# A change to a kernel

A Trainium2 kernel in raw Bass. Each change is traced through the code before it is run; then its result is given, and at the end why.

## The inputs

From the reference program:

~~~python
D_MODEL = 1024
BATCH = 1
SEQ = 256
DEPTH = 2
HEAD_DIM = 64
ATT_HEADS = D_MODEL // HEAD_DIM
ATT_WIDTH = ATT_HEADS * HEAD_DIM
ROT_DIM = HEAD_DIM // 4
ROPE_THETA = 500000.0
DILATED_PATTERNS = ((128, 1), (512, 4), (2048, 16))
MAX_REACH = 2048
Q_BLOCK = 128
SSM_WIDTH = D_MODEL // 2
SSM_GROUP = 16
SSM_GROUPS = SSM_WIDTH // SSM_GROUP
SSM_STATE = 64
POOL_WIDTH = 2 * D_MODEL
POOL_WINDOWS = (2, 4, 8, 16)
POOL_GROUP = POOL_WIDTH // len(POOL_WINDOWS)
EVEN_IN = 4 * ATT_WIDTH + 2 * SSM_WIDTH
EVEN_OUT = ATT_WIDTH + SSM_WIDTH
ODD_IN = 2 * POOL_WIDTH
N_EVEN = (DEPTH + 1) // 2
N_ODD = DEPTH // 2
RMS_EPS = 1e-6
RET_HEAD_DIM = 128
RET_WIDTH = D_MODEL // 2
RET_HEADS = RET_WIDTH // RET_HEAD_DIM
HGRN_HEAD_DIM = 128
HGRN_WIDTH = D_MODEL - RET_WIDTH
HGRN_HEADS = HGRN_WIDTH // HGRN_HEAD_DIM
MIX_WIDTH = RET_WIDTH + HGRN_WIDTH
IN_WIDTHS = [RET_WIDTH] * 4 + [HGRN_WIDTH] * 5
IN_COLS = sum(IN_WIDTHS)
RET_CHUNK = 128
HGRN_CHUNK = 64
ROPE_BASE = 10000.0
def setup_inputs(seed=0):
    out = dict(first_inputs(seed))
    for name, value in second_inputs(seed + 1).items():
        if name != "x":
            out[name + "_2"] = value
    return out
def setup_inputs(seed=0):
    import zlib
    import numpy as np
    out = dict(_drawn_inputs(seed))
    spreads = {}
    factors = {'ssm_a_re': 8.0,
     'ssm_glu_b': 5.917,
     'norm1_g_2': 2.822,
     'ret_norm_g_2': 6.363,
     'hgrn_norm_g_2': 6.573,
     'lower_bounds_2': 8.0,
     'norm2_g_2': 4.292,
     'final_norm_g_2': 2.832}
    for name, (base, spread) in spreads.items():
        noise = np.random.default_rng([zlib.crc32(name.encode()), seed]).standard_normal(out[name].shape)
        drawn = base * np.exp(spread * noise) if base else spread * noise
        out[name] = __import__('jax').numpy.asarray(drawn.astype(out[name].dtype))
    for name, factor in factors.items():
        out[name] = (out[name] * factor).astype(out[name].dtype)
    return out
~~~

## The kernel

This version passes the check below. Parts that the changes do not touch are left out, as marked.

~~~python
from contextlib import ExitStack
import math
import numpy as np
import concourse.bass as bass
from concourse import mybir
F32 = mybir.dt.float32
F32R = mybir.dt.float32r
U8 = mybir.dt.uint8
ALU = mybir.AluOpType
ACT = mybir.ActivationFunctionType
X = mybir.AxisListType.X
P = 128
S = 256
D = 1024
NT = S // P
DC = D // P
HEADS, HD = 16, 64
# ... lines 18 to 21 left out
SB = S // SL
WINDOWS = (2, 4, 8, 16)
POOL_W = 2048
RH, RD = 4, 128
LEVELS = 8
NE, CAP, FF = 16, 32, 1024
# ... lines 28 to 33 left out
MASKED = -1e30
# ... lines 35 to 52 left out
def constants():
# ... lines 54 to 58 left out
    mult = (d <= 128).astype(float) + ((d % 4 == 0) & (d <= 512)) + ((d % 16 == 0) & (d <= 2048))
# ... lines 60 to 78 left out
    for w, win in enumerate(WINDOWS):
        m = ((d >= 0) & (d < win)) / np.minimum(i + 1.0, win) - (d == 0)
        mt = m.T
# ... lines 82 to 88 left out
    masks[:, 0] = a == b
    for l in range(1, LEVELS):
        h = 1 << (l - 1)
        masks[:, l] = (a // (2 * h) == b // (2 * h)) & (a // h != b // h)
# ... lines 93 to 99 stand in the diff
    def go(self, ins):
        self.n += 1
        ins.then_inc(self.sem, 1)
    def settle(self):
        self.eng.wait_ge(self.sem, self.n)
    def link(self, ins):
        self.go(ins)
        self.settle()
def build(nc, a, out):
    with ExitStack() as ctx:
        def sb(name, shape, dt=F32):
            return ctx.enter_context(nc.sbuf_tensor(name, shape, dt))
        def sem(name):
            return ctx.enter_context(nc.semaphore(name))
        WORK = 17920
        shared = [("ring", [P, RING, SLOT]), ("xs", [P, NT, D]), ("xT", [P, DC, S]), ("work", [P, WORK])]
        with ExitStack() as names:
            ring, xs, xT, work = [names.enter_context(nc.sbuf_tensor(n, shape, F32)) for n, shape in shared]
        ring_r, xs_r, xT_r, work_r = [sb(n + "_parts", shape, F32R) for n, shape in shared]
# ... lines 119 to 125 left out
        DP = [ctx.enter_context(nc.psum_tensor(f"dense{i}", [P, 2, 512], F32)) for i in range(2)]
        WB = [ctx.enter_context(nc.psum_tensor(f"bank{i}", [P, 512], F32)) for i in range(4)]
# ... lines 128 to 133 left out
        ident = cn("ident")
        def area(at, pattern, **sizes):
            n = 1
            for v in sizes.values():
                n *= v
            assert at + n <= WORK, (at, n)
            return work[:, at:at + n].rearrange(pattern, **sizes)
        q_tok = area(0, "p (i n) -> p i n", i=NT, n=D)
        k_tok = area(2048, "p (i n) -> p i n", i=NT, n=D)
        v_tok = area(4096, "p (i n) -> p i n", i=NT, n=D)
        gaT = area(6144, "p (c s) -> p c s", c=8, s=S)
        uT = area(8192, "p (c s) -> p c s", c=4, s=S)
# ... lines 146 to 152 stand in the diff
        cs = area(6144, "p (f n) -> p f n", f=2, n=SSM_TILES * SB)
        u_steps = area(8192, "p (c i b) -> p c i b", c=4, i=SL, b=SB)
        u_blocks = area(9216, "p (t b) -> p t b", t=SSM_TILES, b=SB)
        y_blocks = u_blocks
# ... lines 157 to 161 left out
        bmat = xs[:, 0, :].rearrange("p (t f m) -> p t f m", f=2, t=SSM_TILES)
        cmat = xs[:, 1, :].rearrange("p (f t m) -> p f t m", f=2, t=SSM_TILES)
        within = [xs[:, 1, P * t:P * t + P] for t in range(8)] + [area(16896 + P * t, "p (n) -> p n", n=P) for t in range(8)]
# ... lines 165 to 167 left out
        by_re = area(16896, "p (f t m) -> p f t m", f=2, t=SSM_TILES, m=32)
        by_im = row[:].rearrange("p (f t m) -> p f t m", f=2, t=SSM_TILES)
        steps = row[:].rearrange("p (t b) -> p t b", t=SSM_TILES)
        eps = sb("eps", [P, 1])
# ... lines 172 to 187 stand in the diff
        gT = area(4096, "p (c s) -> p c s", c=16, s=S)
        poolm = area(12288, "p (w n) -> p w n", w=4, n=3 * P)
        part = lambda at: work_r[:, at:at + 4096].rearrange("p (c s) -> p c s", c=16)
        mix_hi, mix_lo = part(8192), part(13824)
        g_hi, g_lo = part(0), part(4096)
        x_lo = xs_r[:].rearrange("p i (c s) -> p c i s", c=DC)
# ... lines 194 to 199 left out
        x_lo2 = work_r[:, 4096:6144].rearrange("p (c i s) -> p c i s", c=DC, i=NT)
# ... lines 201 to 208 left out
        kdiag = xs[:, 0, :].rearrange("p (h s) -> p h s", h=RH)
        kmix = [xs[:, 0, :], xs[:, 1, :]]
# ... lines 211 to 272 left out
        for u in range(len(units)):
            extra = [(u - m) % WHEEL - 2 for m in MOE if 0 <= u - m < 6 * NE and 2 <= (u - m) % WHEEL < 2 + EXTRA]
            two = u in SPLIT and 2 * units[u][1] * units[u][2] > SLOT
            place.append(None if extra else len(user))
            high_place.append(None if extra else place[u] + two)
            slot_no.append(RING + extra[0] if extra else place[u] % RING)
# ... lines 279 to 285 stand in the diff
            return sum(4 if v in QUARTERED else 1 for v in SPLIT if v <= u)
        def free_at(t):
            return user[t - RING] + 1 if t >= RING else None
        def slot_of(u, parts=None):
            _, k, n = units[u]
            of = lambda mem, t, at=0: mem[:, t % RING, at:at + k * n].rearrange("p (k n) -> p k n", k=k)
# ... lines 292 to 318 left out
        dense_out = sem("dense_out")
        eps_set = sem("eps_set")
        gated = sem("gated")
        pv_done = sem("pv_done")
# ... lines 323 to 349 left out
        sc_ps = sem("sc_ps")
        sc_max = sem("sc_max")
        sc_exp = sem("sc_exp")
# ... lines 353 to 359 stand in the diff
        masks_set = sem("masks_set")
        router_in = sem("router_in")
        decay_in = sem("decay_in")
# ... lines 363 to 408 left out
        def _(sp):
# ... lines 410 to 413 left out
            def load(u):
                src, k, n = units[u]
                if place[u] >= RING:
                    sp.wait_ge(unit_done, free_at(place[u]))
                sp.dma_start(slot_of(u), src).then_inc(landed[place[u] % RING], 16)
            for u in range(FIRST2[0]):
                load(u)
            for l in range(2):
# ... lines 422 to 425 left out
                def load_moe(e, j, turn=None):
# ... lines 427 to 437 left out
                    if j < 4:
                        src = halves[j % 2][bass.ds(e, 1), :, 4 * (j // 2):4 * (j // 2) + 4, :]
                        src, dst = src.rearrange("o p k n -> (o p) k n"), slot_mem(s).rearrange("p (k n) -> p k n", k=4)
                    else:
                        src = down[bass.ds(e, 1), :, 2 * (j - 4):2 * (j - 4) + 2, :, :]
                        src = src.rearrange("o p q b n -> (o p) q (b n)")
                        dst = slot_mem(s).rearrange("p (q n) -> p q n", q=2)
                    sp.dma_start(dst, src).then_inc(landed[s], 16)
# ... lines 446 to 453 left out
            sp.dma_start(out.rearrange("(i p) n -> p i n", p=P), xs[:]).then_inc(out_sent, 16)
            sp.wait_ge(out_sent, 16)
        @block.gpsimd
        def _(gp):
            own = Chain(gp, pool_own)
            g = nc.gpsimd
            gp.wait_ge(x_in, 16)
            gp.dma_start(b_rows, a["ssm_b"].rearrange("p (c f n) -> p c f n", c=4, f=2)).then_inc(bmat_in, 16)
# ... lines 462 to 465 left out
            gp.wait_ge(xt_ps, 4)
            gp.dma_start(cmat, a["ssm_c"].rearrange("p (f t m) -> p f t m", f=2, t=SSM_TILES)).then_inc(cmat_in, 16)
            gp.wait_ge(small_in, 32)
            gp.wait_ge(phi_ready, 1)
            for c in range(4):
# ... lines 471 to 477 left out
                g.tensor_tensor(angle, angle, whole, ALU.subtract).then_inc(frac_ready, 1)
                gp.wait_ge(frac_ready, c + 1)
            for w, t in enumerate((q_tok, k_tok)):
                gp.wait_ge(dense_out, 3 + 2 * w)
                hv = t.rearrange("p i (h c) -> p i h c", c=HD)
                for i in range(NT):
                    x1, x2 = hv[:, i, :, 0:8], hv[:, i, :, 8:16]
                    cc = cn("rope_c").rearrange("p (i c) -> p i c", i=NT)[:, i:i + 1, :].to_broadcast([P, HEADS, 8])
                    ss = cn("rope_s").rearrange("p (i c) -> p i c", i=NT)[:, i:i + 1, :].to_broadcast([P, HEADS, 8])
# ... lines 487 to 491 left out
                    g.tensor_tensor(x1, t4[0], t4[1], ALU.subtract).then_inc(rope_done, 1)
                    g.tensor_tensor(x2, t4[2], t4[3], ALU.add).then_inc(rope_done, 1)
                    gp.wait_ge(rope_done, 4 * w + 2 * i + 2)
            def high_part(u):
                gp.wait_ge(landed[slot_no[u]], 16 * count_in[u])
                gp.wait_ge(unit_done, free_at(high_place[u]))
                g.tensor_copy(slot_of(u, True)[0], slot_of(u)).then_inc(pool_hi_done, 1)
            gp.wait_ge(x_hi_done, 1)
            g.tensor_tensor(x0_lo, xT[:].rearrange("p c (i s) -> p c i s", i=NT),
                            x0_hi.bitcast(F32).rearrange("p c (i s) -> p c i s", i=NT), ALU.subtract).then_inc(x_lo_done, 1)
            gp.wait_ge(ssm_done, 1)
# ... lines 503 to 511 stand in the diff
            gp.wait_ge(x_ready, 4)
            n_rot = 0
            for l in range(2):
                for w, t in enumerate((rq_tok, rk_tok)):
                    gp.wait_ge(dense_out, 26 + 11 * l + 7 + w)
                    hv = t.rearrange("p i (h c) -> p i h c", c=RD)
                    for i in range(NT):
                        x1, x2 = hv[:, i, :, 0:64], hv[:, i, :, 64:128]
                        cc = cn("rot_c").rearrange("p (i c) -> p i c", i=NT)[:, i:i + 1, :].to_broadcast([P, RH, 64])
                        ss = cn("rot_s").rearrange("p (i c) -> p i c", i=NT)[:, i:i + 1, :].to_broadcast([P, RH, 64])
# ... lines 522 to 526 left out
                        g.tensor_tensor(x1, t4[0], t4[1], ALU.subtract).then_inc(rot_done, 1)
                        g.tensor_tensor(x2, t4[2], t4[3], ALU.add).then_inc(rot_done, 1)
                        n_rot += 2
                        gp.wait_ge(rot_done, n_rot)
                gp.wait_ge(sel_ready, l + 1)
                with gp.Fori(0, NE) as e:
                    gp.wait_ge(csel_sb, e + (NE * l + 1))
                    gp.wait_ge(gt_ps, e + ((NE + 1) * l + 1))
                    for i in range(NT):
                        g.tensor_tensor(wsel[:, i], csel[:, i:i + 1, :].to_broadcast([P, 4, CAP]),
                                        aff[:, i, bass.ds(e, 1)].unsqueeze(2).to_broadcast([P, 4, CAP]),
                                        ALU.mult).then_inc(wsel_sb, 1)
            gp.wait_ge(rot_done, n_rot)
            gp.dma_start(row[:], a["final_norm_g_2"].rearrange("(o n) -> o n", o=1).partition_broadcast(P)).then_inc(row_in, 16)
        @block.scalar
        def _(act):
# ... lines 543 to 550 left out
            def rms(i, src):
                own.link(s.activation(xs[:, i, :], src, ACT.Square, accum_out=ssq[:, i:i + 1]))
                s.activation(std[:, i:i + 1], ssq[:, i:i + 1], ACT.Sqrt, scale=1.0 / D, bias=eps[:]).then_inc(std_ready, 1)
# ... lines 554 to 563 left out
            def tok_out(u, dst, lo, scale=1.0, d=None):
                act.wait_ge(unit_done, u + 1)
                s.activation(dst[:, :, lo:lo + 512], DP[u % 2 if d is None else d][:], ACT.Copy, scale=scale).then_inc(dense_out, 1)
            def t_out(u, dst, c0, func=ACT.Copy, d=None):
                act.wait_ge(unit_done, u + 1)
                s.activation(dst[:, c0:c0 + 4, :], DP[u % 2 if d is None else d][:].rearrange("p b (c s) -> p (b c) s", c=2),
                             func).then_inc(dense_out, 1)
# ... lines 571 to 576 left out
            s.activation(small[:, 1, :], vc("log_dt"), ACT.Exp).then_inc(tiny, 1)
# ... lines 578 to 580 left out
            s.activation(small[:, 5, :], small[:, 4, :], ACT.Exp).then_inc(tiny, 1)
# ... lines 582 to 584 left out
            s.activation(small[:, 8:10, :], small[:, 8:10, :], ACT.Sin, scale=TURN).then_inc(tiny, 1)
# ... lines 586 to 588 left out
            def sincos(c):
                act.wait_ge(frac_ready, c + 1)
                angle = cs[:, :, 4 * SB * c:4 * SB * (c + 1)]
                s.activation(angle, angle, ACT.Sin, scale=TURN).then_inc(cs_ready, 1)
# ... lines 593 to 596 left out
            def bpow_transposed(k):
                act.wait_ge(bt_ps, k + 1)
                both = bass.AP(tensor=cs.tensor, offset=B_AT + 2 * k * P, ap=[[WORK, P], [2048, 2], [P, 2], [1, P]])
                s.activation(both, WB[2 + k % 2][:].rearrange("p (f t n) -> p f t n", f=2, t=2), ACT.Copy).then_inc(bt_sb, 1)
            def gelu(c):
                act.wait_ge(y_ps, c + 1)
                s.activation(y_blocks[:, 4 * c:4 * c + 4, :], WB[2 + c % 2][:, 0:S].rearrange("p (t b) -> p t b", t=4),
                             ACT.Gelu_apprx_tanh).then_inc(yb_sb, 1)
            def tokens_out(i):
# ... lines 606 to 617 stand in the diff
                    act.wait_ge(unit_done, free_at(high_place[u]))
                s.activation(slot_of(u, True)[0], slot_of(u), ACT.Copy).then_inc(hi_done, 1)
            act.wait_ge(unit_done, 1)
            s.activation(u_steps, DP[0][:].rearrange("p z (c b i) -> p (z c) i b", c=2, i=SL), ACT.Copy).then_inc(dense_out, 1)
# ... lines 622 to 628 left out
            tok_out(1, q_tok, 0, HD ** -0.5)
            tok_out(2, q_tok, 512, HD ** -0.5)
# ... lines 631 to 636 left out
            high_part(9)
            tok_out(5, v_tok, 0)
            high_part(10)
            tok_out(6, v_tok, 512)
            for b in range(8):
                act.wait_ge(qk_ps, b + 1)
                dst = (qT if b < 4 else kT)[:, 2 * (b % 4):2 * (b % 4) + 2, :]
# ... lines 644 to 662 stand in the diff
            for g in range(4):
                high_part(16 + g)
                tok_out(14 + g, u_tok, 512 * g)
                for b in range(2):
# ... lines 667 to 669 left out
            for g in range(4):
                high_part(20 + g)
                t_out(18 + g, gT, 4 * g, ACT.Silu)
            for g, more in enumerate(((24, 25), (26,), (27,), ())):
                for u in more:
                    high_part(u)
                act.wait_ge(gated, 4 * (g + 1))
                s.activation(g_hi[:, 4 * g:4 * g + 4, :], gT[:, 4 * g:4 * g + 4, :], ACT.Copy).then_inc(g_hi_done, 1)
            high_part(28)
            high_part(29)
            high_part(30)
# ... lines 681 to 683 left out
            s.activation(lbt[:, 2, :], lbt[:, 0, :], ACT.Sigmoid, scale=-1.0).then_inc(lb_sig, 1)
            for l in range(2):
# ... lines 686 to 691 left out
                for d in range(2):
# ... lines 693 to 695 left out
                    s.activation(decays[:, 1 - d], z, ACT.Sigmoid).then_inc(dense_out, 1)
                    s.activation(k2[:, d], z, ACT.Sigmoid, scale=-1.0).then_inc(dense_out, 1)
# ... lines 698 to 719 left out
                for j in range(NT):
                    own.link(s.activation(rtmp[:], WB[2 + j][:], ACT.Square, scale=RD ** -0.5,
                                          accum_out=stat[:, 0, j:j + 1]))
                s.activation(stat[:, 1, 0:2], stat[:, 0, 0:2], ACT.Sqrt, scale=1.0 / 512, bias=eps[:]).then_inc(head_std, 1)
# ... lines 724 to 734 left out
                for j in range(NT):
                    for h in range(RH):
                        own.link(s.activation(rtmp[:, 0:P], WB[2 + j][:, h * P:(h + 1) * P], ACT.Square,
                                              accum_out=stat[:, 2, 4 * j + h:4 * j + h + 1]))
                t_out(u + 8, rgT, 0, ACT.Silu, d=0)
                s.activation(stat[:, 3, :], stat[:, 2, :], ACT.Sqrt, scale=1.0 / RD, bias=eps[:]).then_inc(head_std, 1)
# ... lines 741 to 746 left out
                for i in range(NT):
                    s.activation(affe[:, i, :], WB[0][:, NE * i:NE * i + NE], ACT.Exp, scale=rstd[:, i:i + 1],
                                 bias=stat[:, 5, i:i + 1], accum_out=stat[:, 6, i:i + 1]).then_inc(lg_exp, 1)
                with act.Fori(0, NE) as e:
                    act.wait_ge(unit_done, e * 6 + (MOE[l] + 4))
                    s.activation(sgate, WB[0][:, 0:256], ACT.Silu).then_inc(sg_sb, 1)
# ... lines 753 to 761 left out
        def _(dve):
# ... lines 763 to 771 left out
            def normalise(i):
                inverse(i)
                ts(xs[:, i, :], x[:, i, :], rstd[:, i:i + 1], None, ALU.mult).then_inc(xs_ready, 1)
            def gain_out(i, name, low=None):
                for half in range(2):
# ... lines 777 to 779 left out
                    if low is not None:
# ... lines 781 to 785 left out
                        tt(low[:, c, i, :], full, hi.bitcast(F32), ALU.subtract).then_inc(xT_ready, 1)
# ... lines 787 to 789 left out
            def norm_between(k, name):
                dve.wait_ge(row_in, 16 * k)
                for i in range(NT):
                    inverse(i)
                    stt(xs[:, i, :], DP[i][:].rearrange("p b n -> p (b n)"), rstd[:, i:i + 1], row[:], ALU.mult,
                        ALU.mult).then_inc(dense_out, 1)
                    dve.wait_ge(dense_out, {1: 14, 2: 24}[k] + i + 1)
                    tt(x[:, i, :], x[:, i, :], xs[:, i, :], ALU.add).then_inc(x_ready, 1)
# ... lines 798 to 824 left out
            tt(sm(9), sm(0), sm(11), ALU.subtract).then_inc(tiny_v, 1)
# ... lines 826 to 872 left out
            tt(steps, sm(2).unsqueeze(2).to_broadcast([P, SSM_TILES, SB]),
               cn("not_first").unsqueeze(1).to_broadcast([P, SSM_TILES, SB]), ALU.mult).then_inc(dve_own, 1)
            own.n += 1
            dve.wait_ge(skip_in, 16 * SL)
            for t in range(SSM_TILES):
                dve.wait_ge(within_ps, t // 4 + 1)
                stt(within[t], ident, skip[:, 4 * (t % 4) + t // 4:4 * (t % 4) + t // 4 + 1], WB[2 + t // 4 % 2][:, P * (t % 4):P * (t % 4) + P], ALU.mult,
                    ALU.add).then_inc(within_sb, 1)
            own.settle()
            for c in range(4):
                here = slice(4 * SB * c, 4 * SB * (c + 1))
                cosb = cs[:, 0:1, here].to_broadcast([P, 2, 4 * SB])
                sinb = cs[:, 1:2, here].to_broadcast([P, 2, 4 * SB])
# ... lines 886 to 895 left out
                own.go(tt(by_cos[:, 0, :], st[:, 0, :], by_sin[:, 1, :], ALU.add))
                own.link(tt(by_cos[:, 1, :], st[:, 1, :], by_sin[:, 0, :], ALU.subtract))
                r = steps[:, 4 * c:4 * c + 4, :].rearrange("p t b -> p (t b)")
                for f in range(2):
                    own.go(v.tensor_tensor_scan(st[:, f, :], r, by_cos[:, f, :], 0.0, ALU.mult, ALU.add))
                own.settle()
                own.go(tt(by_cos, st, cosb, ALU.mult))
                own.link(tt(by_sin, st, sinb, ALU.mult))
# ... lines 904 to 917 stand in the diff
                else:
                    dve.wait_ge(hi_done, SCALAR_HIGH.index(u) + 1)
                hi, lo = slot_of(u, True)
                if quarter is None:
                    tt(lo, slot_of(u), hi.bitcast(F32), ALU.subtract).then_inc(lo_done, 1)
                    return
                k = slice(units[u][1] * quarter // 4, units[u][1] * (quarter + 1) // 4)
                tt(lo[:, k], slot_of(u)[:, k], hi[:, k].bitcast(F32), ALU.subtract).then_inc(lo_done, 1)
# ... lines 926 to 963 stand in the diff
            for g in range(4):
                low_part(16 + g)
                for b in range(2):
                    n = 2 * g + b
                    dve.wait_ge(mix_sb, n + 1)
                    c = slice(2 * n, 2 * n + 2)
                    tt(mix_lo[:, c, :], WB[n % 4][:].rearrange("p (c s) -> p c s", c=2), mix_hi[:, c, :].bitcast(F32),
                       ALU.subtract).then_inc(mix_lo_done, 1)
            for g in range(4):
                low_part(20 + g)
            for g, more in enumerate(((24, 25), (), (26,), ())):
                for u in more:
                    low_part(u)
                dve.wait_ge(unit_done, 23 + g)
                d = DP[g % 2]
# ... lines 979 to 982 left out
                c = slice(4 * g, 4 * g + 4)
                tt(g_lo[:, c, :], gT[:, c, :], g_hi[:, c, :].bitcast(F32), ALU.subtract).then_inc(g_lo_done, 1)
            for u in (27, 28, 29, 30):
                low_part(u)
            norm_between(2, "n1_0")
            tt(lbt[:, 0, :], vc("lb1"), vc("lb0"), ALU.subtract).then_inc(lb_diff, 1)
            v.memset(ones[:], 1.0).then_inc(zero_set, 1)
            for l in range(2):
# ... lines 991 to 994 left out
                for d in range(2):
                    dve.wait_ge(dense_out, DO + 4 + 2 * d)
# ... lines 997 to 1003 left out
                    if d == 1:
                        tt(kdiag, k2[:, 0], k2[:, 1], ALU.add).then_inc(lv_ready, 1)
# ... lines 1006 to 1008 left out
                def pick(n):
                    dve.wait_ge(lv_ps, 9 * l + n + 1)
                    for tl in range(NT):
                        src = WB[2 * (n % 2) + tl][:].rearrange("p (h t) -> p h t", h=RH)
# ... lines 1013 to 1021 left out
                def operands(n):
# ... lines 1023 to 1025 left out
                    both = [[RH * S + half, 2], [2 * half, nb], [1, half]]
# ... lines 1027 to 1068 left out
                def merge(k):
                    gain, gate = ((f"ret_{l}", rgT), (f"hgrn_{l}", hgT))[k]
                    for b in range(2):
                        dve.wait_ge(gm_ps, 4 * l + 2 * (1 - k) + b + 1)
                        both = slice(4 * k + 2 * b, 4 * k + 2 * b + 2)
# ... lines 1074 to 1078 left out
                        tt(m_lo[:, both, :], mT[:, both, :], m_hi[:, both, :].bitcast(F32), ALU.subtract).then_inc(gm_sb, 1)
                dve.wait_ge(dense_out, DO + 10)
# ... lines 1081 to 1084 left out
                for j in range(NT):
                    tt(mix[:, j, 0:512].rearrange("p (h n) -> p h n", h=RH), WB[2 + j][:].rearrange("p (h n) -> p h n", h=RH),
                       stat[:, 3, 4 * j:4 * j + 4].unsqueeze(2).to_broadcast([P, RH, P]), ALU.mult).then_inc(mix_tok, 1)
                dve.wait_ge(dense_out, DO + 11)
                merge(0)
                for i in range(NT):
# ... lines 1091 to 1094 left out
                    tt(x[:, i, :], x[:, i, :], DP[i][:].rearrange("p b n -> p (b n)"), ALU.add).then_inc(x_ready, 1)
# ... lines 1096 to 1104 left out
                tt(aff, affe, stat[:, 6, 2:4].unsqueeze(2).to_broadcast([P, NT, NE]), ALU.mult).then_inc(aff_sb, 1)
# ... lines 1106 to 1130 left out
                def choose(e, first=False):
                    if not first:
                        dve.wait_ge(wsel_sb, e * 2 + 2 * NE * l)
                    tt(csel, slot[:, :, bass.ds(e, 1)].to_broadcast([P, NT, CAP]),
                       cn("slots").unsqueeze(1).to_broadcast([P, NT, CAP]), ALU.is_equal).then_inc(csel_sb, 1)
# ... lines 1136 to 1153 left out
                for i in range(NT):
                    for b in range(2):
                        tt(x[:, i, 512 * b:512 * b + 512].rearrange("p (r n) -> p r n", r=2),
                           x[:, i, 512 * b:512 * b + 512].rearrange("p (r n) -> p r n", r=2),
                           DP[b][:, :, 256 * i:256 * i + 256], ALU.add).then_inc(x_ready, 1)
# ... lines 1159 to 1165 left out
            for i in range(NT):
                inverse(i)
                stt(xs[:, i, :], x[:, i, :], rstd[:, i:i + 1], row[:], ALU.mult, ALU.mult).then_inc(final_done, 1)
        @block.tensor
        def _(pe):
            mm, tr = nc.tensor.matmul, nc.tensor.transpose
# ... lines 1172 to 1198 left out
            def t_unit(u, act_T, d, slots=()):
                w = slot_of(u, u in SPLIT)
                nk = units[u][1]
                arrived(u)
                for c in range(4):
                    ahead(slots, c)
                    for k in range(nk):
                        if u in SPLIT:
                            last = products(d[:, c // 2, (c % 2) * S:(c % 2 + 1) * S].rearrange("p (i s) -> p i s", i=NT),
                                            [t[:, k, c * P:(c + 1) * P] for t in w],
                                            [act_T[0][:, k, :].rearrange("p (i s) -> p i s", i=NT), act_T[1][:, k]],
                                            k == 0, k == nk - 1)
                            continue
                        last = mm(d[:, c // 2, (c % 2) * S:(c % 2 + 1) * S], w[:, k, c * P:(c + 1) * P],
                                  act_T[:, k, :], start=k == 0, stop=k == nk - 1)
                last.then_inc(unit_done, 1)
            def rows_unit(u, act_T, first, last_unit, slots=()):
                w = slot_of(u, u in SPLIT)
                arrived(u)
                for i in range(NT):
                    for n in range(2):
                        ahead(slots, 2 * i + n)
                        for k in range(4):
                            if u in SPLIT:
                                last = products(DP[i][:, n, :], [t[k][:, i * P:(i + 1) * P] for t in act_T],
                                                [t[:, k, 512 * n:512 * n + 512] for t in w], first and k == 0,
                                                last_unit and k == 3)
                                continue
                            last = mm(DP[i][:, n, :], act_T[k][:, i * P:(i + 1) * P], w[:, k, 512 * n:512 * n + 512],
                                      start=first and k == 0, stop=last_unit and k == 3)
                    if i == 0 and last_unit:
                        last.then_inc(tile0_ps, 1)
                last.then_inc(unit_done, 1)
            count = {"xs": 0, "xT": 0}
            def transpose_x(i):
                count["xs"] += 1
                pe.wait_ge(xs_ready, count["xs"])
# ... lines 1236 to 1261 left out
            def blocks(_):
                pe.wait_ge(dense_out, 1)
# ... lines 1264 to 1307 left out
            def outputs(c):
# ... lines 1309 to 1314 left out
                for t in tiles_of(c):
                    o, at = WB[2 + c % 2][:, SB * (t % 4):SB * (t % 4) + SB], SB * (t % 4)
                    mm(o, within[t], u_blocks[:, t, :], start=True, stop=False, skip_group_check=True)
                    for f in range(2):
                        last = mm(o[:, 1:SB], cpow[f][:, t, :], state[c % 2][:, f, at:at + SB - 1], start=False, stop=f == 1,
                                  skip_group_check=True)
                last.then_inc(y_ps, 1)
            def by_token(_):
                pe.wait_ge(yb_sb, 4)
                pe.wait_ge(drive_used, 4)
                for c in range(4):
                    for j in range(4):
                        for i in range(SL):
                            t, r = 4 * c + j, slice(32 * i, 32 * i + 32)
                            last = mm(WB[i][32 * j:32 * j + 32, SB * c:SB * c + SB], ident[r, r], y_blocks[r, t, :],
                                      start=True, stop=True)
                last.then_inc(yt_ps, 1)
            SSM_STEP = {"U": blocks, "G": bpow_transposes, "T": within_blocks, "V": drives, "Y": outputs, "R": by_token}
            def qk_transposes(b):
                src = q_tok if b < 4 else k_tok
# ... lines 1335 to 1337 left out
                if b >= 4:
                    pe.wait_ge(qk_sb, b - 3)
                for c in range(2):
                    for i in range(NT):
# ... lines 1342 to 1375 stand in the diff
            t_unit(0, xT, DP[0], [[], [at(b_transposes, 0)], [], []])
            for m in range(1, 11):
                if m > 1:
                    pe.wait_ge(dense_out, read_out[m - 2])
                if m < 7:
                    slots = [[at(SSM_STEP[w[0]], int(w[1:] or 0)) for w in SSM_STEPS.get(4 * (m - 1) + c, "").split()]
                             for c in range(4)]
                    token_unit(m, xT[:].rearrange("p k (i s) -> p k i s", i=NT), DP[m % 2], slots)
                elif m == 7:
                    t_unit(m, xT, DP[m % 2], [[at(qk_transposes, 2 * c), at(qk_transposes, 2 * c + 1)] for c in range(4)])
# ... lines 1386 to 1409 stand in the diff
            for g in range(4):
                if g >= 2:
                    pe.wait_ge(dense_out, 16 + g - 1)
                if g == 1:
                    pe.wait_ge(dense_out, 16)
                token_unit(14 + g, (xT_r, x_lo), DP[g % 2], [[], [], [second_tile], []] if g == 0 else ())
                pe.wait_ge(dense_out, 16 + g + 1)
                for b in range(2):
# ... lines 1418 to 1420 left out
                    for c in range(2):
                        ch = 4 * g + 2 * b + c
                        o = WB[n % 4][:, c * S:(c + 1) * S]
                        mm(o, u_tok[:, 0, ch * P:(ch + 1) * P], poolm[:, g, 0:S], start=True, stop=False)
                        last = mm(o[:, P:S], u_tok[:, 1, ch * P:(ch + 1) * P], poolm[:, g, S:3 * P], start=False,
                                  stop=True)
                    last.then_inc(mix_ps, 1)
            for g in range(4):
                pe.wait_ge(dense_out, 16 + 4 + g - 1)
                t_unit(18 + g, (xT_r, x_lo), DP[g % 2])
            for g in range(4):
                if g < 2:
                    pe.wait_ge(dense_out, 16 + 8 - 1 + g)
# ... lines 1434 to 1442 left out
            for l in range(2):
# ... lines 1444 to 1497 left out
                def ret_out(h):
                    if h == 0:
                        pe.wait_ge(mix_tok, 4 * l + 2)
                        pe.wait_ge(dense_out, DO + 9)
# ... lines 1502 to 1507 left out
                def mix_transposes(k):
                    if k == 0:
                        pe.wait_ge(mix_tok, 4 * (l + 1))
                    for b in range(2):
                        for c in range(2):
                            for i in range(NT):
                                ch = 4 * k + 2 * b + c
# ... lines 1515 to 1525 left out
                for n in range(9):
                    if n == 1 and l == 0:
                        pe.wait_ge(dense_out, DO)
                    if n >= 2:
                        pe.wait_ge(dense_out, DO + read_out[n - 2])
# ... lines 1531 to 1534 left out
                pe.wait_ge(dense_out, DO + 11)
# ... lines 1536 to 1564 left out
                def gather(e):
                    if isinstance(e, int) and e == 0:
                        pe.wait_ge(xs_ready, count["xs"])
# ... lines 1568 to 1579 left out
                def expert(e, j0, turn=None, more=True):
# ... lines 1581 to 1608 left out
                    for j in range(2):
                        w = in_place(4 + j)
                        for qq in range(2):
                            for b in range(2):
                                q = 2 * j + qq
                                for r in range(4):
                                    at = qq * 2 * FF + b * FF + 256 * r
                                    last = mm(WB[3][32 * r:32 * r + 32, 0:256], hidT[:, b, 32 * q:32 * q + 32],
                                              w[:, at:at + 256], start=q == 0 and b == 0, stop=q == 3 and b == 1,
                                              skip_group_check=True)
# ... lines 1619 to 1638 left out
def layout(inputs):
    g = {k: np.asarray(v) for k, v in inputs.items()}
    cols = lambda v: v.reshape(-1, P).T
# ... lines 1642 to 1680 left out
~~~

## The check

Each version is built for the chip and then run in the instruction-level simulator with its race detector on. The run must end, and the outputs must be finite and agree with the reference within bounds. A version can fail by a data race, a semaphore race, a deadlock, NaN or inf, wrong values, a read of memory that it has not written, or a refusal by the build. The simulator fills memory that was never written with NaN and refuses most reads of bytes that still belong to an earlier tile. The race detector takes semaphore waits and drains, with what follows from them, as order. Queue order serves between TensorE's matmuls and transposes, except in the row-tile case below; on another engine it does not order a compute instruction's write after an earlier compute instruction's read, whatever the distance. It also counts as data races, when nothing orders them, two engines on one PSUM bank and 32-partition quadrant, reads included; two matmuls from different row tiles of one tiling mode into one bank and quadrant; and two Pool instructions in which different Q7 cores both read or both write the same 16 partitions, the cores being counted from each operand's start partition. A wait on an engine's compute instruction covers its earlier compute instructions. Most reads of SBUF or PSUM bytes last written under another tensor's name are refused, padding included.

## Change 1, to the kernel above

~~~diff
--- before.py
+++ after.py
@@ -93,7 +93,8 @@
     return con, pool.reshape(P, -1), decay.reshape(P, -1), masks.reshape(P, -1)
 SSM_STEPS = {1: "U", 2: "G0 G1 G2 G3", 3: "G4 G5 G6 G7", 4: "V0 V1", 5: "T0 T1", 6: "T2 T3", 9: "Y0 V2", 10: "V3", 11: "Y1",
              13: "Y2", 14: "Y3", 16: "R"}
-HEAD_STEPS = {8: (0, 1, 2, 2, 3), 9: (3, 4, 5, 7, 8), 10: (8, 9, 10, 12, 13), 11: (13, 14, 15, 17, 18)}
+PAIR_STEPS = {0: "S0", 3: "T0 S1", 4: "O0", 5: "T1 S2", 6: "O1", 7: "T2 S3", 8: "O2", 9: "T3 S4", 10: "O3", 12: "T4 S5", 13: "O4",
+              14: "T5 S6", 15: "O5", 16: "T6 S7", 17: "O6", 18: "T7", 19: "O7"}
 class Chain:
     def __init__(self, eng, sem):
         self.eng, self.sem, self.n = eng, sem, 0
@@ -146,7 +147,6 @@
         gsT = area(9216, "p (c s) -> p c s", c=4, s=S)
         qT = area(10240, "p (c s) -> p c s", c=8, s=S)
         kT = area(12288, "p (c s) -> p c s", c=8, s=S)
-        mT0 = q_tok.rearrange("p i n -> p (i n)").rearrange("p (c s) -> p c s", c=8)
         B_AT, C_AT = 10240, 2048
         bpow = [area(B_AT + 2048 * f, "p (t n) -> p t n", t=SSM_TILES, n=P) for f in range(2)]
         cpow = [area(C_AT + 2048 * f, "p (t n) -> p t n", t=SSM_TILES, n=P) for f in range(2)]
@@ -172,16 +172,17 @@
         warm = sb("warm", [P, 1])
         yg = uT
         sg = area(16896, "p (c s) -> p c s", c=4, s=S)
-        esc = [area(14336 + 384 * b, "p (k n) -> p k n", k=3, n=P) for b in range(2)]
-        escT = [area(15104 + 384 * b, "p (k n) -> p k n", k=3, n=P) for b in range(2)]
-        nmax = area(15872, "p (h i) -> p h i", h=HEADS, i=NT)
-        esum = area(15904, "p (h i) -> p h i", h=HEADS, i=NT)
-        erec = area(15936, "p (h i) -> p h i", h=HEADS, i=NT)
-        att = xs
+        esc = area(14336, "p (h k n) -> p h k n", h=2, k=3, n=P)
+        escT = area(15104, "p (h k n) -> p h k n", h=2, k=3, n=P)
+        scale = area(15872, "p (h i n) -> p h i n", h=2, i=NT, n=P)
+        nmax = area(16384, "p (h i) -> p h i", h=HEADS, i=NT)
+        esum = area(16416, "p (h i) -> p h i", h=HEADS, i=NT)
+        erec = area(16448, "p (h i) -> p h i", h=HEADS, i=NT)
+        attT = xs[:].rearrange("p i (c s) -> p (i c) s", s=S)
         x0_lo = work_r[:, 0:2048].rearrange("p (c i s) -> p c i s", c=DC, i=NT)
         x0_hi = work_r[:, 2048:4096].rearrange("p (c s) -> p c s", c=DC)
-        m0_lo = work_r[:, 0:2048].rearrange("p (c s) -> p c s", c=DC)
-        m0_hi = x0_hi
+        m0_hi = work_r[:, 0:2048].rearrange("p (c s) -> p c s", c=DC)
+        m0_lo = work_r[:, 6144:8192].rearrange("p (c s) -> p c s", c=DC)
         gs_hi = work_r[:, 8192:9216].rearrange("p (c s) -> p c s", c=4)
         gs_lo = work_r[:, 9216:10240].rearrange("p (c s) -> p c s", c=4)
         u_tok = area(0, "p (i n) -> p i n", i=NT, n=POOL_W)
@@ -279,7 +280,7 @@
             loads[slot_no[u]] += 1
             count_in.append(loads[slot_no[u]])
             user += [] if extra else [u] * (1 + two)
-        POOL_HIGH = [11, 12]
+        POOL_HIGH = [11, 12, 13]
         SCALAR_HIGH = [u for u in SPLIT if u not in POOL_HIGH]
         QUARTERED = [FIRST2[l] + n for l in range(2) for n in (6, 7)]
         def vector_lows(u):
@@ -353,7 +354,7 @@
         et_ps = sem("et_ps")
         et_sb = sem("et_sb")
         o_sb = sem("o_sb")
-        at_ps = sem("at_ps")
+        scale_sb = sem("scale_sb")
         at_sb = sem("at_sb")
         out_sent = sem("out_sent")
         masks_in = sem("masks_in")
@@ -503,9 +504,9 @@
             gp.dma_start(row[:], a["post_norm"][0:1, :].partition_broadcast(P)).then_inc(row_in, 16)
             own.link(g.tensor_copy(gs_hi, gsT))
             g.tensor_tensor(gs_lo, gsT, gs_hi.bitcast(F32), ALU.subtract).then_inc(gs_lo_done, 1)
-            high_part(11)
-            high_part(12)
-            gp.wait_ge(pv_done, HEADS)
+            for u in POOL_HIGH:
+                high_part(u)
+            gp.wait_ge(pv_done, HEADS // 2)
             gp.dma_start(poolm, a["pool_mat"].rearrange("p (w n) -> p w n", w=4)).then_inc(pool_in, 16)
             gp.wait_ge(x_ready, 2)
             gp.dma_start(row[:], a["post_norm"][1:2, :].partition_broadcast(P)).then_inc(row_in, 16)
@@ -606,12 +607,14 @@
                 act.wait_ge(yt_ps, 1)
                 s.activation(yg.rearrange("p c (b i) -> p i c b", i=SL)[:, i],
                              WB[i][:, 0:S].rearrange("p (c b) -> p c b", c=4), ACT.Copy).then_inc(yg_ready, 1)
-            def exps(h):
-                act.wait_ge(sc_max, 2 * h + 2)
-                s.activation(esc[h % 2][:, 0:1, :], esc[h % 2][:, 0:1, :], ACT.Exp, scale=-1.0,
-                             bias=nmax[:, h, 0:1], accum_out=esum[:, h, 0:1]).then_inc(sc_exp, 1)
-                s.activation(esc[h % 2][:, 1:3, :], esc[h % 2][:, 1:3, :], ACT.Exp, scale=-1.0,
-                             bias=nmax[:, h, 1:2], accum_out=esum[:, h, 1:2]).then_inc(sc_exp, 1)
+            def exps(n):
+                for h in (2 * n, 2 * n + 1):
+                    act.wait_ge(sc_max, 2 * h + 2)
+                    e = esc[:, h % 2]
+                    s.activation(e[:, 0:1, :], e[:, 0:1, :], ACT.Exp, scale=-1.0, bias=nmax[:, h, 0:1],
+                                 accum_out=esum[:, h, 0:1]).then_inc(sc_exp, 1)
+                    s.activation(e[:, 1:3, :], e[:, 1:3, :], ACT.Exp, scale=-1.0, bias=nmax[:, h, 1:2],
+                                 accum_out=esum[:, h, 1:2]).then_inc(sc_exp, 1)
             def high_part(u):
                 act.wait_ge(landed[place[u] % RING], 16 * count_in[u])
                 if high_place[u] > place[u]:
@@ -644,19 +647,19 @@
                 s.activation(dst, WB[b % 4][:].rearrange("p (c s) -> p c s", c=2), ACT.Copy).then_inc(qk_sb, 1)
             s.activation(x0_hi, xT[:], ACT.Copy).then_inc(x_hi_done, 1)
             t_out(7, gsT, 0, ACT.Silu)
-            for h in range(HEAD_STEPS[8][-1] - 1):
-                exps(h)
+            exps(0)
+            exps(1)
             act.wait_ge(unit_done, 9)
             for c in range(4):
                 s.activation(sg[:, c, :], DP[0][:, c // 2, (c % 2) * S:(c % 2 + 1) * S], ACT.Sigmoid,
                              bias=vc("glu_b", c)).then_inc(dense_out, 1)
-            for n in (9, 10):
-                for h in range(HEAD_STEPS[n - 1][-1] - 1, min(HEAD_STEPS[n][-1] - 1, HEADS)):
-                    exps(h)
-                t_out(n, gaT, 4 * (n - 9), ACT.Silu)
-            for h in range(HEAD_STEPS[10][-1] - 1, HEADS):
-                exps(h)
-            high_part(13)
+            exps(2)
+            exps(3)
+            t_out(9, gaT, 0, ACT.Silu)
+            exps(4)
+            t_out(10, gaT, 4, ACT.Silu)
+            for n in (5, 6, 7):
+                exps(n)
             high_part(14)
             norm_between(13, 1)
             high_part(15)
@@ -904,14 +907,6 @@
                 tt(st[:, 0, :], by_cos[:, 0, :], by_sin[:, 1, :], ALU.subtract).then_inc(state_ready, 1)
                 tt(st[:, 1, :], by_cos[:, 1, :], by_sin[:, 0, :], ALU.add).then_inc(state_ready, 1)
                 dve.wait_ge(state_ready, 2 * c + 2)
-            def spread_heads(hb):
-                dve.wait_ge(pv_done, 4 * hb + 4)
-                own.link(v.reciprocal(erec[:, 4 * hb:4 * hb + 4, :], esum[:, 4 * hb:4 * hb + 4, :]))
-                for i in range(NT):
-                    src = WB[3][:].rearrange("p (h i n) -> p i h n", h=4, i=NT)[:, i]
-                    rec = erec[:, 4 * hb:4 * hb + 4, i:i + 1].to_broadcast([P, 4, HD])
-                    tt(att[:, i, 256 * hb:256 * hb + 256].rearrange("p (h n) -> p h n", h=4), src, rec,
-                       ALU.mult).then_inc(o_sb, 1)
             def low_part(u, quarter=None):
                 if u in POOL_HIGH:
                     dve.wait_ge(pool_hi_done, POOL_HIGH.index(u) + 1)
@@ -926,38 +921,54 @@
             low_part(9)
             low_part(10)
             am = cn("attmask")
-            for h in range(HEADS + 1):
-                if h < HEADS:
-                    dve.wait_ge(sc_ps, h + 1)
-                    if h >= 2:
-                        dve.wait_ge(et_ps, h - 1)
-                    v.tensor_tensor_reduce(esc[h % 2][:, 0, :], WB[h % 2][:, 0:P], am[:, 0:P], -1.0, -MASKED,
-                                           ALU.add, ALU.min, nmax[:, h, 0:1]).then_inc(sc_max, 1)
-                    v.tensor_tensor_reduce(esc[h % 2][:, 1:3, :].rearrange("p k n -> p (k n)"), WB[h % 2][:, P:3 * P],
-                                           am[:, P:3 * P], -1.0, -MASKED, ALU.add, ALU.min,
-                                           nmax[:, h, 1:2]).then_inc(sc_max, 1)
-                if h >= 1:
-                    dve.wait_ge(et_ps, h)
-                    if h >= 3:
-                        dve.wait_ge(pv_done, h - 2)
-                    v.tensor_copy(escT[(h - 1) % 2].rearrange("p k n -> p (k n)"),
-                                  WB[2][:, 0:3 * P]).then_inc(et_sb, 1)
-                if h >= 5 and (h - 5) % 4 == 0:
-                    spread_heads((h - 5) // 4)
-                if h == 5:
+            def gated_heads(b):
+                both = slice(2 * b, 2 * b + 2)
+                if b == 0:
+                    dve.wait_ge(dense_out, 14)
+                own.link(tt(attT[:, both, :], attT[:, both, :], gaT[:, both, :], ALU.mult))
+                own.link(v.tensor_copy(m0_hi[:, both, :], attT[:, both, :]))
+                tt(m0_lo[:, both, :], attT[:, both, :], m0_hi[:, both, :].bitcast(F32), ALU.subtract).then_inc(at_sb, 1)
+            between = {4: lambda: low_part(11), 7: lambda: low_part(13)}
+            for n in range(HEADS // 2 + 1):
+                if n >= 1:
+                    dve.wait_ge(et_ps, n)
+                    for h in range(2):
+                        v.tensor_copy(escT[:, h].rearrange("p k n -> p (k n)"), WB[2 + h][:, 0:3 * P]).then_inc(et_sb, 1)
+                if n < HEADS // 2:
+                    dve.wait_ge(sc_ps, n + 1)
+                    for h in range(2):
+                        v.tensor_tensor_reduce(esc[:, h, 0, :], WB[h][:, 0:P], am[:, 0:P], -1.0, -MASKED,
+                                               ALU.add, ALU.min, nmax[:, 2 * n + h, 0:1]).then_inc(sc_max, 1)
+                        v.tensor_tensor_reduce(esc[:, h, 1:3, :].rearrange("p k n -> p (k n)"), WB[h][:, P:3 * P],
+                                               am[:, P:3 * P], -1.0, -MASKED, ALU.add, ALU.min,
+                                               nmax[:, 2 * n + h, 1:2]).then_inc(sc_max, 1)
+                if n in between:
+                    between[n]()
+                if n >= 1:
+                    dve.wait_ge(pv_done, n)
+                    for i in range(NT):
+                        v.tensor_copy(attT[:, n - 1, i * P:(i + 1) * P], WB[2 + i][:, 3 * P:4 * P]).then_inc(o_sb, 1)
+                if n < HEADS // 2:
+                    dve.wait_ge(sc_exp, 4 * n + 4)
+                    own.link(v.reciprocal(erec[:, 2 * n:2 * n + 2, :], esum[:, 2 * n:2 * n + 2, :]))
+                    tt(scale.rearrange("p h i n -> p (h i) n"), ident.unsqueeze(1).to_broadcast([P, 4, P]),
+                       erec[:, 2 * n:2 * n + 2, :].rearrange("p h i -> p (h i)").unsqueeze(2).to_broadcast([P, 4, P]),
+                       ALU.mult).then_inc(scale_sb, 1)
+                if n == 2:
                     dve.wait_ge(dense_out, 12)
                     own.link(tt(sg, sg, yg, ALU.mult))
                     tt(gsT, gsT, sg, ALU.mult).then_inc(ssm_done, 1)
-                if h in (9, 13):
-                    low_part(11 if h == 9 else 12)
-            spread_heads(3)
-            for b in range(4):
-                dve.wait_ge(at_ps, b + 1)
-                both = slice(2 * b, 2 * b + 2)
-                own.link(tt(mT0[:, both, :], WB[b][:].rearrange("p (c s) -> p c s", c=2), gaT[:, both, :], ALU.mult))
-                own.link(v.tensor_copy(m0_hi[:, both, :], mT0[:, both, :]))
-                tt(m0_lo[:, both, :], mT0[:, both, :], m0_hi[:, both, :].bitcast(F32), ALU.subtract).then_inc(at_sb, 1)
-            low_part(13)
+                if n == 4:
+                    low_part(12)
+                if n == 5:
+                    dve.wait_ge(o_sb, 8)
+                    gated_heads(0)
+                    gated_heads(1)
+                if n == 7:
+                    dve.wait_ge(o_sb, 12)
+                    gated_heads(2)
+            dve.wait_ge(o_sb, HEADS)
+            gated_heads(3)
             low_part(14)
             norm_between(1, "pre1")
             low_part(15)
@@ -1342,34 +1353,37 @@
                         ch = 2 * (b % 4) + c
                         last = tr(WB[b % 4][:, (2 * c + i) * P:(2 * c + i + 1) * P], src[:, i, ch * P:(ch + 1) * P], ident)
                 last.then_inc(qk_ps, 1)
-            def head_step(h):
-                if h == 0:
+            def scores(n):
+                if n == 0:
                     pe.wait_ge(qk_sb, 8)
-                if h < HEADS:
-                    if h >= 2:
-                        pe.wait_ge(sc_max, 2 * h - 2)
-                    r, c = slice(64 * (h % 2), 64 * (h % 2) + 64), h // 2
-                    mm(WB[h % 2][:, 0:P], qT[r, c, 0:P], kT[r, c, 0:P], start=True, stop=True)
-                    mm(WB[h % 2][:, P:3 * P], qT[r, c, P:S], kT[r, c, :], start=True, stop=True).then_inc(sc_ps, 1)
-                if 1 <= h <= HEADS:
-                    g = h - 1
-                    pe.wait_ge(sc_exp, 2 * g + 2)
-                    if g >= 1:
-                        pe.wait_ge(et_sb, g)
+                else:
+                    pe.wait_ge(sc_max, 4 * n)
+                for q, cols, keys in ((slice(0, P), slice(0, P), slice(0, P)), (slice(P, S), slice(P, 3 * P), slice(0, S))):
+                    for h in range(2):
+                        r = slice(64 * h, 64 * h + 64)
+                        last = mm(WB[h][:, cols], qT[r, n, q], kT[r, n, keys], start=True, stop=True)
+                last.then_inc(sc_ps, 1)
+            def turned(n):
+                pe.wait_ge(sc_exp, 4 * n + 4)
+                pe.wait_ge(scale_sb, n + 1)
+                if n >= 1:
+                    pe.wait_ge(o_sb, 2 * n)
+                for h in range(2):
                     for k in range(3):
-                        last = tr(WB[2][:, k * P:(k + 1) * P], esc[g % 2][:, k, :], ident)
-                    last.then_inc(et_ps, 1)
-                if h >= 2:
-                    g = h - 2
-                    pe.wait_ge(et_sb, g + 1)
-                    if g % 4 == 0 and g >= 4:
-                        pe.wait_ge(o_sb, 2 * (g // 4))
-                    o = WB[3][:].rearrange("p (h i n) -> p h i n", h=4, i=NT)[:, g % 4]
-                    e = escT[g % 2]
-                    vh = v_tok[:, :, g * HD:(g + 1) * HD]
-                    mm(o[:, 0, :], e[:, 0, :], vh[:, 0, :], start=True, stop=True)
-                    mm(o[:, 1, :], e[:, 1, :], vh[:, 0, :], start=True, stop=False)
-                    mm(o[:, 1, :], e[:, 2, :], vh[:, 1, :], start=False, stop=True).then_inc(pv_done, 1)
+                        last = mm(WB[2 + h][:, k * P:(k + 1) * P], esc[:, h, k, :], scale[:, h, (k + 1) // 2, :], start=True,
+                                  stop=True)
+                last.then_inc(et_ps, 1)
+            def values(n):
+                pe.wait_ge(et_sb, 2 * n + 2)
+                for i, j, k, start, stop in ((0, 0, 0, True, True), (1, 0, 1, True, False), (1, 1, 2, False, True)):
+                    for h in range(2):
+                        r, at = slice(64 * h, 64 * h + 64), (2 * n + h) * HD
+                        last = mm(WB[2 + i][r, 3 * P:4 * P], v_tok[:, j, at:at + HD], escT[:, h, k, :], start=start, stop=stop,
+                                  skip_group_check=True)
+                last.then_inc(pv_done, 1)
+            PAIR_STEP = {"S": scores, "T": turned, "O": values}
+            def pair_slots(m):
+                return [[at(PAIR_STEP[w[0]], int(w[1:])) for w in PAIR_STEPS.get(4 * (m - 8) + c, "").split()] for c in range(4)]
             def at(step, n):
                 return lambda: step(n)
             read_out = (1, 2, 3, 4, 5, 6, 7, 8, 12, 13, 14)
@@ -1386,24 +1400,17 @@
                 else:
                     if m == 8:
                         pe.wait_ge(yg_ready, 4)
-                    b = HEAD_STEPS[m]
                     if m == 9:
                         pe.wait_ge(x_lo_done, 1)
-                    t_unit(m, yg if m == 8 else (x0_hi, x0_lo), DP[m % 2], [[at(head_step, h) for h in range(b[c], b[c + 1])] for c in range(4)])
+                    t_unit(m, yg if m == 8 else (x0_hi, x0_lo), DP[m % 2], pair_slots(m))
             pe.wait_ge(gs_lo_done, 1)
             pe.wait_ge(dense_out, 14)
             rows_unit(11, [[t[:, c, :] for c in range(4)] for t in (gs_hi, gs_lo)], True, False,
-                      [[at(head_step, h) for h in range(HEAD_STEPS[11][c], HEAD_STEPS[11][c + 1])] for c in range(4)])
-            pe.wait_ge(o_sb, 8)
-            for b in range(4):
-                for c in range(2):
-                    for i in range(NT):
-                        ch = 2 * b + c
-                        last = tr(WB[b][:, (2 * c + i) * P:(2 * c + i + 1) * P], att[:, i, ch * P:(ch + 1) * P], ident)
-                last.then_inc(at_ps, 1)
+                      pair_slots(11))
             for n in range(2):
                 pe.wait_ge(at_sb, 2 * n + 2)
-                rows_unit(12 + n, [[t[:, 4 * n + c, :] for c in range(4)] for t in (m0_hi, m0_lo)], False, n == 1)
+                rows_unit(12 + n, [[t[:, 4 * n + c, :] for c in range(4)] for t in (m0_hi, m0_lo)], False, n == 1,
+                          () if n else pair_slots(12))
             transpose_x(0)
             tile_in_xT()
             pe.wait_ge(pool_in, 16)
~~~

### Trace

1. Hunks in diff order.
   - `HEAD_STEPS` becomes `PAIR_STEPS`, keyed 0..19 by quarter of units 8..12.
   - `mT0` is dropped.
   - `esc`, `escT`, `scale`, `nmax`, `esum`, `erec` are re-laid in `work`. `attT` views `xs`, `m0_hi` moves to 0:2048 and `m0_lo` to 6144:8192.
   - `POOL_HIGH` gains 13. `at_ps` goes and `scale_sb` comes.
   - Pool does `high_part(13)` and waits `pv_done` 8.
   - ACT `exps` works on pairs and `high_part(13)` leaves it.
   - DVE loses `spread_heads` and gets a pair loop plus `gated_heads`.
   - PE gets `scores`, `turned`, `values`. The output transposes go, and unit 12 carries slots.

2. Layout in `work`. `esc` takes 14336..15104, `escT` ..15872, `scale` 512 elements to 16384, `nmax` to 16416, `esum` to 16448, `erec` to 16480. `sg` starts at 16896, so these are disjoint. Earlier users of 15968..16480 are in left-out lines; all new writes there come after `sc_ps` of pair 0, behind all of PE's earlier work.

3. Does the math hold? `scores(n)` uses partitions 64h of chunk n, which is head 2n+h. `turned` computes esc.T @ diag(1/sum), with diagonal index `(k + 1) // 2` = 0,1,1 for k=0,1,2. Block 0 is query tile 0 and blocks 1,2 are tile 1, so this matches. `values` gives v.T @ escT, with (i,j,k) = (0,0,0), (1,0,1), (1,1,2). The output is [64 dims, 128 queries] at partitions 64h. `attT[:, n - 1, i * P:...]` then has channel chunk n-1 and token i*128+q, the layout of `gaT`. Masked entries exponentiate to 0 as before. Values agree.

4. PSUM flags. In bank WB[3] the first matmul of h=0 has start and clears quadrants 0,1; h=1 clears quadrants 2,3. The two accumulating matmuls follow with nothing between them that starts in those quadrants. The Trainium skill's PSUM page makes the zero region bank × written quadrants, so neither head loses its bits. All 128 partitions of columns 384:512 are written before DVE copies them.

5. Row tiles. `scores` h=0 (rows 0-63) writes WB[0] and h=1 (rows 64-127) writes WB[1], never a shared bank. `turned` and `values` contract over 128 rows; `values` differs only in column tile. WB[1] held full-row qk transposes earlier, but `qk_sb` 8 stands between them. No collision of row tiles.

6. Bank ordering against DVE.
   - `scores(n)` waits `sc_max` 4n, all four reduces of pairs below n.
   - `turned(n)` waits `o_sb` 2n. DVE trip n gives the copies of pair n-1, total 2n, and its `et_sb` copies precede those.
   - `values(n)` waits `et_sb` 2n+2, both copies of pair n.
   - DVE reads 384:512 after `pv_done` n.
   Thus PE and DVE never overlap in WB[0..3]. For n=0 `qk_sb` 8 covers ACT's reads of all four banks.

7. SBUF reuse. DVE rewrites `esc` in trip n after `et_ps` n, so `turned(n-1)` is over. `scale` is covered by the same wait. `escT` in trip n needs `values(n-2)` done: trip n-1 waited `pv_done` n-1. `erec` is linked before the scale product, and `esum` is covered by `sc_exp` 4n+4. One `exps` adds four increments per pair, so the counts fit.

8. Run the first trips for deadlock. S0 in unit 8 gives `sc_ps` 1; DVE makes `sc_max` 4, ACT `exps(0)` makes `sc_exp` 4, DVE `scale_sb` 1; T0 and S1 run in quarter 3. `exps(1)` needs S1 only, and unit 8 then ends. Unit 9: O0 waits `et_sb` 2 from trip 1; T1 waits `scale_sb` 2 and `o_sb` 2, both from trip 1 after O0. Trip 2 needs T1, S2, O1 and `exps(2)`, which follows the sigmoids after unit 8. `dense_out` 12 is met. T2 waits `scale_sb` 3, issued before that wait.

9. Middle. Trip 3 needs O2 in unit 10 quarter 0; unit 10 enters at `dense_out` 12. Trip 4 needs T3, S4, then `low_part(11)`, then O3. `high_part(11)` follows `ssm_done` from trip 2. T4 in unit 11 needs `scale_sb` 5, placed before `low_part(12)`. Unit 11 waits `dense_out` 14: `exps(4)` then `t_out(10)`, both free. The old code also needed parts 11 and 12 with units 10 and 11 respectively unfinished, so their ring waits are reachable here too.

10. Trip 5 waits `o_sb` 8 of 10 and `dense_out` 14, and increments `at_sb` twice, which unit 12 awaits (2). It needs O4 at quarter 13, not unit 12. T5 and O5 follow by trips 5 and 6. No cycle.

11. Question: can `low_part(13)` in trip 7 block T7, which sits inside unit 12? T7 needs `scale_sb` 8, after it. `high_part(13)` waits `free_at(high_place[13])`, and RING is left out. If units 9..13 each take two places, 13's high place is 18 and 12's is 16. A need for unit 12 itself would take RING 3, and then part 12 would need unit 11 finished at a point inside unit 11 of the passing order, which would hang. With RING 4 or more the need is at most `unit_done` 12, reached before S7. Not a cycle on that reading.

12. Last trip. T7 needs `sc_exp` 32 and `o_sb` 14; O7 needs `et_sb` 16; DVE trip 8 gives `o_sb` 16, then `gated_heads(3)` gives `at_sb` 4 for unit 13. Ends.

13. Does `m0_lo` destroy `gaT`? Chunk b is multiplied under `own.link` first, and only the same chunks are overwritten. ACT's writes are behind `dense_out` 14. `m0_hi` lands on `x0_lo`, last read by unit 10, which the same 14 covers. `v_tok` at 4096..6144 is untouched. Both parts are written and read through `work_r`, `attT` through `xs`; the names agree.

14. `attT` overwrites `bmat`, `cmat` and `within`; `pv_done` 1 follows every PE reader. Reads by `gated_heads` wait `o_sb` 8, 12, 16 for chunks 0-3, 4-5, 6-7. Later `xs` writers follow units that waited `at_sb` 4.

15. Pool. `poolm` at 12288..13824 covers `kT`, whose last read is S7; `pv_done` 8 equals values(7). `pool_hi_done` indices 1,2,3 match the order 11,12,13, and `SCALAR_HIGH.index` moves by itself. The DVE low order 9..14 stays ascending.

16. Weighing: no fault found. The riskiest new access is the write of `m0_lo` over `gaT`, closed by `own.link(tt(attT..., gaT...))` and `dense_out` 14. The residual risk is the unseen ring size behind `low_part(13)` and unseen names. The forecast is that it passes.

Verdict before the run: it passes the check (chance of passing: 86 in 100).

### Result

The version passed the check. It also gave the right result on a Trainium2 chip.

## Why change 1 passed

A near version deadlocked:

~~~text
DeadlockException: Deadlock detected!
simulate(): machine quiescent with 29 timeline(s) still parked — deadlock:
  core 0 I-1613: parked on SemWait { wait: SyncWait { sync_type: semaphore, id: 112, ant_name: Some("pool_hi_done"), wait_mode: sem_ge_imm, wait_value: Some(1), wait_reg: None }, receive_overhead_ns: 7 }
  core 0 I-3375: parked on SemWait { wait: SyncWait { sync_type: semaphore, id: 171, ant_name: Some("scale_sb"), wait_mode: sem_ge_imm, wait_value: Some(3), wait_reg: None }, receive_overhead_ns: 12 }
[cut]
~~~

From that version to this one:

~~~diff
--- before.py
+++ after.py
@@ -929,5 +929,5 @@
                 own.link(v.tensor_copy(m0_hi[:, both, :], attT[:, both, :]))
                 tt(m0_lo[:, both, :], attT[:, both, :], m0_hi[:, both, :].bitcast(F32), ALU.subtract).then_inc(at_sb, 1)
-            between = {2: lambda: low_part(11), 3: lambda: low_part(12), 7: lambda: low_part(13)}
+            between = {4: lambda: low_part(11), 7: lambda: low_part(13)}
             for n in range(HEADS // 2 + 1):
                 if n >= 1:
@@ -959,4 +959,6 @@
                     own.link(tt(sg, sg, yg, ALU.mult))
                     tt(gsT, gsT, sg, ALU.mult).then_inc(ssm_done, 1)
+                if n == 4:
+                    low_part(12)
                 if n == 5:
                     dve.wait_ge(o_sb, 8)
~~~

The easiest place to break is where DVE takes `low_part(11)` inside the pair loop. It waits `pool_hi_done` 1, and Pool gives that only in `high_part(11)`, which in program order follows `gp.wait_ge(ssm_done, 1)`. DVE itself raises `ssm_done`, at the end of trip `n == 2`.

The near version had `2: lambda: low_part(11)`. `between[n]()` runs before trip 2's scale product and before its `ssm_done` block, so DVE waits for Pool and Pool waits for DVE. The message fits: one timeline is parked on `pool_hi_done` 1 (likely DVE), another on `scale_sb` 3 (likely PE in `turned(2)`), whose increment stands after the blocked call in trip 2.

This version has `4: lambda: low_part(11)`, two trips after `ssm_done`. `low_part(12)` moves to the end of trip 4, so `scale_sb` 5 is issued before it and T4 in unit 11 is not held by it. Whether a call for part 12 in trip 3 would hang by itself is not run.

The deciding rule comes from the code: on one in-order engine, a wait must not stand ahead of the increment that its producer needs. The message confirms it.

The trace in hindsight. Steps 8 and 9 decided it. Step 8 sets `dense_out` 12 and `scale_sb` 3 in trip 2. Step 9 records that "`high_part(11)` follows `ssm_done` from trip 2" while `low_part(11)` stands in trip 4, the order that the near version reversed.

Step 16 ranks the write over `gaT` as riskiest, though the near version's hang lay in the low-part order.

Step 11 rested on an assumed place count and the unseen `RING`. Step 9 leaned on the old code for the ring waits. Step 2 left earlier users of 15968..16480 to unseen lines. The pass settles these for the simulator, and the chip run gave the right result too.

To carry over. When work that waits on another engine is placed inside a loop, find what that engine waits for first, and check that the loop issues the increment in an earlier trip or earlier in the same one.
